# A change to a kernel

A Trainium2 kernel in Tile. Each change is traced through the code before it is run; then its result is given, and at the end why.

## The inputs

From the reference program:

~~~python
D_MODEL = 1024
BATCH = 1
SEQ = 2048
DEPTH = 1
D_INNER = D_MODEL
HEAD_DIM = 64
N_HEADS = D_INNER // HEAD_DIM
N_MIXERS = 2
GRID_W = 64
NA_ROWS = 8
NA_COLS = 16
NA_QBLOCK = 16
NA_KBLOCK = NA_QBLOCK + NA_COLS
DIL_PAIRS = ((128, 1), (512, 4), (2048, 16))
N_DIL_GROUPS = len(DIL_PAIRS)
RMS_EPS = 1e-6
NEG_INF = -1e30
kernel_name = "hybrid_natten_dilated_encoder"
_drawn_inputs = setup_inputs
def setup_inputs(seed: int = 0) -> dict:
    key = jax.random.key(seed)
    ks = jax.random.split(key, 10)
    f32 = jnp.float32
    n_in_a = 4 * D_INNER
    n_in_b = (3 * N_DIL_GROUPS + 1) * D_INNER
    return {
        "x": jax.random.normal(ks[0], (BATCH, SEQ, D_MODEL), f32),
        "norm_0": 1.0 + 0.02 * jax.random.normal(ks[1], (D_MODEL,), f32),
        "w_in_0": jax.random.normal(ks[2], (D_MODEL, n_in_a), f32) * D_MODEL ** -0.5,
        "rpb_0": 0.02 * jax.random.normal(ks[3], (N_HEADS, 2 * NA_ROWS - 1, 2 * NA_COLS - 1), f32),
        "w_out_0": jax.random.normal(ks[4], (D_INNER, D_MODEL), f32) * D_INNER ** -0.5,
        "norm_1": 1.0 + 0.02 * jax.random.normal(ks[5], (D_MODEL,), f32),
        "w_in_1": jax.random.normal(ks[6], (D_MODEL, n_in_b), f32) * D_MODEL ** -0.5,
        "w_out_1": jax.random.normal(ks[7], (D_INNER, D_MODEL), f32) * D_INNER ** -0.5,
        "norm_f": 1.0 + 0.02 * jax.random.normal(ks[8], (D_MODEL,), f32),
    }
def setup_inputs(seed=0):
    import zlib
    import numpy as np
    out = dict(_drawn_inputs(seed))
    spreads = {}
    factors = {'norm_0': 8.0, 'rpb_0': 24.106, 'norm_f': 8.985}
    for name, (base, spread) in spreads.items():
        noise = np.random.default_rng([zlib.crc32(name.encode()), seed]).standard_normal(out[name].shape)
        drawn = base * np.exp(spread * noise) if base else spread * noise
        out[name] = __import__('jax').numpy.asarray(drawn.astype(out[name].dtype))
    for name, factor in factors.items():
        out[name] = (out[name] * factor).astype(out[name].dtype)
    return out
~~~

## The kernel

This version passes the check below. Parts that the changes do not touch are left out, as marked.

~~~python
from contextlib import ExitStack
import numpy as np
import concourse.bass as bass
import concourse.tile as tile
from concourse import mybir
from concourse._compat import with_exitstack
from concourse.masks import make_identity
F32 = mybir.dt.float32
F32R = mybir.dt.float32r
BF16 = mybir.dt.bfloat16
I32 = mybir.dt.int32
AF = mybir.ActivationFunctionType
# ... lines 13 to 15 left out
S, D, H, HD = 2048, 1024, 16, 64
# ... lines 17 to 27 left out
PLAIN = 6
# ... lines 29 to 35 left out
MASK_ALL = sum(sum(n) for n in MASK_N[:2])
LAST_ALL = sum(MASK_N[2])
KINDS = {"q": 0, "k": 4, "v": 8, "g": 12}
def mask_table():
    out = []
    for t, (u0, u1) in enumerate(TYPE_ROWS):
        T = (0, 1, 3)[t]
        for c, (v0, v1) in enumerate(TYPE_COLS):
            C = (0, 1, 3)[c]
# ... lines 45 to 59 left out
def build(ctx, tc, x, xr, xt, wg, rpb, last, w_out, n0, nf, masks, out):
# ... lines 61 to 76 left out
    qp = pool("qp", 2)
    vp = pool("vp", 2)
    vhalf = []
    def vh(shape, dt, nm):
# ... lines 81 to 84 left out
    sp = pool("sp", 2)
    xp = pool("xp", 8)
    mkp = pool("mkp", 1)
    pt = pool("pt", 1)
    mp = pool("mp", 10)
    ep = pool("ep", 2)
# ... lines 91 to 93 left out
    lp = pool("lp", 1)
# ... lines 95 to 103 left out
    for _ in range(8):
# ... lines 105 to 115 left out
    def rsqrt(y, m, n):
# ... lines 117 to 120 left out
        for _ in range(3):
# ... lines 122 to 132 left out
    def load_item(it):
# ... lines 134 to 138 left out
        elif kind == "w":
# ... lines 140 to 142 left out
    def use_item(it):
# ... lines 144 to 149 left out
        elif kind == "w":
# ... lines 151 to 252 left out
    def consume(n, asked=False, turn=False):
        for _ in range(n):
# ... lines 255 to 284 left out
    def must(*keys):
        assert all(k in written for k in keys), keys
        for n in range(len(later) - 1, -1, -1):
            if later[n][1] in keys:
                for _ in range(n + 1):
# ... lines 290 to 295 left out
    def give(kind, hp, c, t, bank_=False):
# ... lines 297 to 300 left out
        to, at = (lambda o: lay(kind, o), of(kind, t)) if bank_ else (lambda o: o, t)
        if kind == "g":
            sg = ev([128, 512], F32, "sg")
            nc.scalar.activation(to(sg), at, AF.Tanh, scale=0.5)
            nc.vector.scalar_tensor_tensor(to(sg), to(sg), 1.0, at, op0=OP.add, op1=OP.mult)
            store(("g", hp, c), 12, lambda: nc.sync.dma_start(sgd[hp][:, s], sg))
            return
        if bank_:
            t = ev([128, 512], F32, kind)
            nc.scalar.activation(to(t), at, AF.Copy, scale=HD ** -0.5 if kind == "q" else 1.0)
        elif kind == "q":
# ... lines 312 to 337 left out
    order7 = (1, 6, 2, 7, 5, 4, 3)
    uses = {1: ("A11", "B11"), 2: ("A12", "B21"), 3: ("S4", "B22"), 4: ("A22", "T4"),
            5: ("S1", "T1"), 6: ("S2", "T2"), 7: ("S3", "T3")}
    quarter = {"A11": 0, "A12": 1, "A21": 2, "A22": 3}
    def seven_products(us, c0, X1, also):
        seq = [(n, P) for n in range(len(us)) for P in order7]
        last = len(us) - 1
        A, F, B, U = {}, {}, {}, {}
        made = [0]
        def load_w(n, f):
            A[n, f] = raw([128, 512], F32, "raw")
            k, j = us[n]
            b = 512 * quarter[f]
            nc.sync.dma_start(A[n, f], wg[KINDS[k] + j, :, b:b + 512])
        def form(n, P):
            src = A[n, uses[P][0]]
# ... lines 354 to 356 left out
        def sum_(n, f):
            a, b, o = {"S1": ("A21", "A22", OP.add), "S2": ("S1", "A11", OP.subtract),
                       "S3": ("A11", "A21", OP.subtract), "S4": ("A12", "S2", OP.subtract)}[f]
            A[n, f] = xp([128, 512], F32, "s") if f in ("S1", "S2") else A[n, {"S3": "A21", "S4": "A12"}[f]]
            nc.vector.tensor_tensor(A[n, f], A[n, a], A[n, b], o)
# ... lines 362 to 374 left out
        def keep(n):
            kind = us[n][0]
            U[n, 1] = ep([128, 512], F32, "p1")
            nc.scalar.activation(lay(kind, U[n, 1]), of(kind, B[n, 1]), AF.Copy)
        def add(n, i, P):
            kind = us[n][0]
            U[n, i] = xp([128, 512], F32, "u")
            nc.vector.tensor_tensor(lay(kind, U[n, i]), of(kind, B[n, P]), lay(kind, U[n, 1]), OP.add)
# ... lines 383 to 389 left out
        def ahead(i, lead=6):
            n, j = divmod(i, 7)
            if j == 5 and n + 2 <= last:
                for f in ("A21", "A22", "A11"):
                    load_w(n + 2, f)
            if j == 0 and n + 1 <= last:
                load_w(n + 1, "A12")
            while made[0] < len(seq) and made[0] <= i + lead:
                form(*seq[made[0]])
                made[0] += 1
            f = {0: "S1", 1: "S2", 2: "S3", 4: "S4"}.get(j)
            if f and n + 1 <= last:
                sum_(n + 1, f)
        def run():
            then = []
            for i, (n, P) in enumerate(seq):
# ... lines 406 to 410 left out
                elif P == 6:
                    add(n, "2", 6)
                elif P == 2:
# ... lines 414 to 417 left out
                elif P == 7:
                    add(n, "3", 7)
                elif P == 5:
                    out_(n, 1, c0 + 1, 5, U[n, "3"], then)
                elif P == 4:
                    out_(n, 1, c0, 4, U[n, 1], then)
                elif P == 3:
                    out_(n, 0, c0 + 1, 3, U[n, "2"], then)
# ... lines 426 to 454 left out
    def split_v(u, a, b, ks=(0, 1), by=None, fresh=True):
        t = VR[u, a, b].rearrange("p (k c) -> p k c", c=256)
        if ks[0] == 0 and (a == 0 if by is None else a == 1) and fresh:
# ... lines 458 to 486 left out
    def stage_one():
        us = [("k", j) for j in range(4)] + [(k, j) for j in range(4) for k in "qg"]
        X1 = {f: [(xs([128, 512], F32R, "h"), xs([128, 512], F32R, "l")) for _ in range(4)]
              for f in ("B12", "B11", "B21", "B22")}
        spot = mkp([128, 3, 512], F32, "spot")
        land = {f: [p([128, n], F32, "land")[:, :512] for _ in range(4)]
                for f, p, n in (("x22", xp, 512), ("x11", vh, 512))}
        land["x12"] = [kp([128, 960], F32, "land")[:, :512] for _ in range(2)] + [xp([128, 512], F32, "land") for _ in range(2)]
        sixth = sixths()
        land["x21"] = [spot[:, k] for k in range(3)] + [lp([128, 512], F32, "land")]
        slots = [(mp, 512)] * 8 + [(sp, 512)] * 2 + sixth[:2] + [(vh, 512)] * 4
        slots += sixth[2:] + [(mp, 512)] * 2 + [(qp, 512)] * 2
        def load(f, k):
            load_x(0, f, k, land[f][k])
        def split(f, t, k, scale=None):
            if f == "T1":
                X1.setdefault(f, []).append((xs([128, 512], F32R, "h"), xs([128, 512], F32R, "l")))
            elif f[0] == "T":
# ... lines 505 to 507 left out
        def load_rows(*hs):
            for t, j in hs:
                rows_in[t, j] = mp([128, 512], F32, "row")
# ... lines 511 to 514 left out
        def also(n, i):
# ... lines 516 to 519 left out
            if m < 8 and i == 2:
                more_rows[m] = xp([128, 512], F32, "row"), xp([128, 512], F32, "row")
# ... lines 522 to 532 left out
            if (n, i) == (-3, 5):
                spot2 = mkp([128, 3, 512], F32, "spot")
                L2["x11"] = [spot2[:, k] for k in range(3)] + [lp([128, 512], F32, "land")]
                for k in range(4):
                    load_x(2, "x11", k, L2["x11"][k])
            if (n, i) == (-2, 2):
                L2["x21"] = [xp([128, 512], F32, "land") for _ in range(4)]
# ... lines 540 to 546 left out
            if n == 0:
                if i == 0:
                    for a, b in ((0, 0), (1, 0), (0, 1)):
                        load_v0(0, a, b)
                    X2["B11"] = [(xs([128, 512], F32R, "h"), xs([128, 512], F32R, "l")) for _ in range(4)]
                    for k in (0, 1):
                        split_to(*X2["B11"][k], L2["x11"][k], None)
                elif i == 1:
                    for a, b in ((1, 1), (0, 2), (1, 2)):
                        load_v0(0, a, b)
                    for k in (2, 3):
                        split_to(*X2["B11"][k], L2["x11"][k], None)
                    split_v(0, 0, 0)
                    split_v(0, 1, 0)
                elif i == 2:
                    X2["B21"] = [(xs([128, 512], F32R, "h"), xs([128, 512], F32R, "l")) for _ in range(4)]
                    split_v(0, 0, 1)
                elif i == 3:
                    split_v(0, 1, 1)
                    L2["x12"] = [vh([128, 512], F32, "land") for _ in range(4)]
# ... lines 567 to 570 left out
                elif i in (4, 5):
                    for k in (0, 1) if i == 4 else (2, 3):
                        split_to(*X2["B21"][k], L2["x21"][k], None)
# ... lines 574 to 581 left out
        load_x(0, "x11", 0, land["x11"][0], parts_[0])
        nc.scalar.activation(onesr, ones, AF.Copy)
        load_v0(0, 1, 0, cols=parts_[0])
        load_x(0, "x11", 0, land["x11"][0], parts_[1])
# ... lines 586 to 588 left out
        for b in (1, 2, 3):
            for j in range(2):
                for a in range(2):
                    if b == 1:
                        load_v0(0, a, b, cols=parts_[j])
                    elif j == 0:
# ... lines 595 to 602 left out
        for k in range(NK):
            if k == 0:
                for h in range(2):
                    if h == 0:
                        split_v(0, 1, 0, (0,), nc.vector)
                    split_to(*(t[:, parts_[h]] for t in X1["B11"][0]), land["x11"][0][:, parts_[h]], gain("x11", 0))
                    if h == 0:
                        split_v(0, 0, 0, (0,), fresh=False)
                    values_of(X1, 0, (2 * h, 2 * h + 1), (0,))
                continue
            elif k == 1:
                split_v(0, 0, 0, (1,))
                split_v(0, 1, 0, (1,))
            elif k in (2, 3):
                split_v(0, 0, 1, (k - 2,))
                split_v(0, 1, 1, (k - 2,))
            elif k % 2 == 0:
# ... lines 620 to 622 left out
            split("B" + f[1:], land[f][k % 4], k % 4, f)
            values_of(X1, 0, (0, 1, 2, 3), (k,))
        for k in range(4):
            split("B12", land["x12"][k], k, "x12")
# ... lines 627 to 631 left out
        for k in range(4):
            split("B22", land["x22"][k], k, "x22")
# ... lines 634 to 655 left out
        for k in range(4):
            y = ev([128, 512], F32, "y")
            a, b, c = land["x11"][k], land["x12"][k], land["x22"][k]
# ... lines 659 to 668 left out
        def t4():
            for k in range(4):
                d = land["x21"][k]
                nc.vector.scalar_tensor_tensor(d, d, gain("x21", k), land["x11"][k], op0=OP.mult, op1=OP.subtract)
        def some(f, x, *ks):
            return lambda: [split(f, land[x][k], k) for k in ks]
        def slot(*is_):
            return lambda: [ahead(i, -1) for i in is_]
        def t1(*ks):
            return lambda: [split("T1", land["x12"][k], k, "x11") for k in ks]
        v = lambda t: lambda: evac_v(1, t, ps[t])
        tile_v(4, some("T2", "x11", 0, 1, 2, 3))
        tile_v(5, v(4), t4, slot(-9), some("T3", "x22", 0, 1))
        tile_v(6, v(5), some("T3", "x22", 2, 3), slot(-8, -7))
# ... lines 683 to 698 left out
    def stage_two():
        x12, x11, x21 = L2["x12"], L2["x11"], L2["x21"]
        x22 = [xp([128, 512], F32, "land") for _ in range(4)]
        sixth = sixths()
        for k in range(4):
            load_x(2, "x22", k, x22[k])
        slots = {"T2": [(mp, 512)] * 8,
                 "T3": [(sp, 512)] * 2 + sixth[:5] + [(lp, 512)],
                 "T4": [(vh, 512)] * 4 + [(mp, 512)] * 2 + [sixth[5], (qp, 512)]}
        def also(n, i):
            if n == 0:
                if i == 0:
                    load_ahead()
                    load_e(0, 0, xp)[0]()
                elif i == 1:
                    load_e(0, 0, xp)[1]()
                    load_masks()
                elif i == 2:
                    for f in load_e(order[1][0], 0, homes=accs):
# ... lines 718 to 735 left out
        def block(f, x, *ks):
            def g():
                if f not in X2:
                    X2[f] = [(xs([128, 512], F32R, "h"), xs([128, 512], F32R, "l")) for _ in range(4)]
# ... lines 740 to 769 left out
        def t1(*ks):
            def g():
                for k in ks:
                    split_to(*X2["B12"][k], x12[k], None)
                X2["T1"] = X2["B12"]
            return g
        pair(0, (8, 9), both(w(0, 3), lambda: spread_rstd(3)), both(lw(1, 0), block("B12", x12, 0, 1)), block("B12", x12, 2, 3),
             block("B22", x22, 0, 1))
        pair(0, (10, 11), both(v(0, 8, 9), block("B22", x22, 2, 3)), t123(0), t123(1), lw(1, 1))
# ... lines 779 to 782 left out
        pair(1, (14,), both(v(1, 13), form("T3", x22, 0)), form("T3", x22, 1))
        pair(1, (15,), both(v(1, 14), lambda: ahead(-9, -1)), form("T3", x22, 2), form("T3", x22, 3))
# ... lines 785 to 789 left out
        for k in range(4):
            hh[k, 2], hl[k, 2] = X2["B11"][k]
            hh[k, 3], hl[k, 3] = X2["B12"][k]
            hh[4 + k, 2], hl[4 + k, 2] = X2["B21"][k]
            hh[4 + k, 3], hl[4 + k, 3] = X2["B22"][k]
# ... lines 795 to 814 left out
    KT, VT, QT, EM, SG, E = {}, {}, {}, {}, {}, {}
# ... lines 816 to 833 left out
    def load_q(p, T):
        must(("q", p, T))
        def queries():
            QT[p, T] = qp([128, 512], F32, "q")
# ... lines 838 to 845 left out
    def load_sg(p, T):
        must(("g", p, T))
        SG[p, T] = sp([128, 512], F32, "sgt")
        nc.sync.dma_start(SG[p, T], sgd[p][:, T * 512:T * 512 + 512])
    def load_e(p, ty, pool_=None, homes=None):
        r0, r1 = (4, 15) if ty == 0 else (0, 15)
        def rows(s):
            t = (homes[s] if homes else (pool_ or ep)([128, 512], F32, "e"))[:, :480]
            E[p, s] = t.rearrange("p (u v) -> p u v", v=32)
            nc.sync.dma_start(t[:, r0 * 32:r1 * 32], rpb[2 * p + s][:, r0 * 32:r1 * 32])
        return [lambda: rows(0), lambda: rows(1)]
    def bias(p, ty, cty):
# ... lines 858 to 861 left out
        for s in range(2):
            t = mp([128, 512], F32, "em")[:, :n]
            EM[p, ty, cty, s] = t
            (nc.gpsimd if attending[0] or not s else nc.vector).tensor_tensor(
                sh(t), E[p, s][:, u0 + 4:u1 + 4, v0 + 8:v1 + 8].rearrange("p u (s v) -> p s u v", v=8), sh(MK[0][:, m0:m0 + n]), OP.add)
    def load_last(p):
        if p % 2:
            ts = [mp([128, 512], F32, "em") for _ in range(6)]
        else:
            m = mkp([128, 1536], F32, "em")
            e = [ep([128, 512], F32, "em") for _ in range(2)]
            ts = [m[:, :288], m[:, 288:576], m[:, 576:960], m[:, 960:1344], e[0], e[1]]
        fs = []
        at = 0
        for cty, n in enumerate(MASK_N[2]):
            for s in range(2):
                EM[p, 2, cty, s] = t = ts.pop(0)[:, :n]
                fs.append(lambda t=t, a=at, n=n, s=s: nc.sync.dma_start(t, last[2 * p + s, :, a:a + n]))
            at += n
        return fs
    X, PT, O, ST = {}, {}, {}, {}
    def scores(i, between=None):
# ... lines 884 to 896 left out
        for j, (C, pst) in enumerate(got):
            n = (r1 - r0) * width(C)
            X[i, C] = [xp([128, 512], F32, f"x{s}")[:, :n] for s in range(2)]
# ... lines 900 to 923 left out
    def places(m):
        p, T = order[m]
        put, at = {}, [1024, 1024]
        for C in range(4):
# ... lines 928 to 932 left out
            for blk in part:
                for s in range(2):
                    h = blk[2] // 64
                    put[C, blk[0], s, h] = at[h]
                    at[h] += 64
        return put
    def turns(m):
# ... lines 940 to 949 left out
        for b in range(2):
# ... lines 951 to 965 left out
            for n in range(max(len(l) for l in lists)):
                for h in range(2):
                    if n < len(lists[h]):
                        o, C, s, at = lists[h][n]
                        q = slice(64 * h, 64 * h + 64)
                        nc.tensor.transpose(banks_[o // 512, h][:k, o % 512:o % 512 + 64], X[2 * m + b, C][s][q, at:at + k], ident[q, q])
# ... lines 972 to 974 left out
    def values(i):
# ... lines 976 to 983 left out
        for C in cs:
            X.pop((i, C))
            full, part = split(C)
            for b, (strip, _, q0, nq) in enumerate(full + part):
                for s in range(2):
                    h = slice(q0 // 64, (q0 + nq) // 64)
                    at = put[C, strip, s, h.start]
                    to = o[s * 64:s * 64 + 64, C * 128 + q0:C * 128 + q0 + nq]
                    nc.tensor.matmul(to.rearrange("d (h q) -> d h q", q=64) if nq > 64 else to,
                                     vt[:k, strip, s * 64:s * 64 + 64], t[:k, h, at:at + 64] if nq > 64 else t[:k, h.start, at:at + 64],
                                     start=b == 0, stop=b == len(full + part) - 1, skip_group_check=True)
        if cs[1] == 3:
            del VT[p, T]
            og = ev([128, 512], F32, "og")
            nc.vector.tensor_tensor(og, o, SG.pop((p, T)), OP.mult)
            def keep():
                nc.sync.dma_start(ogd[T][:, :, slot(T, p)], og.rearrange("p (i q) -> p i q", i=4))
                written.add(("og", p, T))
                stored_at[p, T] = clock[0]
            store(("og", p, T), 4, keep)
    late = {}
    def late_loads():
        for j in range(2):
            nc.sync.dma_start(accs[j], bass.AP(tensor=nf.tensor, offset=nf.offset + 512 * j,
                                               ap=[[0, 128], [1, 512]]))
            store(("nf", j), 36, lambda j=j: nc.scalar.activation(accs[j], accs[j], AF.Copy, scale=float(D) ** 0.5 * NF_SCALE))
        late["nf"] = accs
    RES, G, Y = {}, {}, {}
    tiles = S // 128
    def og_ready(n):
        T = n // 4
        return all(("og", p, T) in written and clock[0] - stored_at[p, T] >= 12 for p in range(NP))
    def load_og(n):
        T, i = divmod(n, 4)
        must(*[("og", p, T) for p in range(NP)])
        G[n] = t = wp([128, NK, 128], F32, "ograw")
        nc.sync.dma_start(t, ogd[T][:, i])
    def load_res(n, j):
        RES[n, j] = rbp([128, 512], F32, "xr")
        nc.sync.dma_start(RES[n, j], x[n * 128:n * 128 + 128, 512 * j:512 * j + 512])
    def split_og(n):
        t = G[n]
        state["event"] = clock[0]
        h, l = wp([128, NK, 128], F32R, "gh"), wp([128, NK, 128], F32R, "gl")
        for j in range(2):
            s = slice(4 * j, 4 * j + 4)
            nc.scalar.activation(h[:, s], t[:, s], AF.Copy)
            nc.vector.tensor_tensor(l[:, s], t[:, s], h[:, s].bitcast(F32), OP.subtract)
        G[n] = [(h[:, i], l[:, i]) for i in range(NK)]
    squared = [0]
    def add_rows(n, j, ps):
        xr = RES.pop((n, j))
        state["event"] = clock[0]
        if n not in Y:
            Y[n] = [None, None], tiny.tile([128, 8], F32, name="st3")
        y, st = (raw if j and n < 3 else ev)([128, 512], F32, "y"), Y[n][1]
        Y[n][0][j] = y
        if n == tiles - 1:
            cut = [slice(0, 256), slice(256, 512)] if j else [slice(0, 512)]
            for s in cut:
                nc.vector.tensor_tensor(y[:, s], ps[:, s], xr[:, s], OP.add)
            for k, s in enumerate(cut):
                to = st[:, (j if k == 0 else 5):(j if k == 0 else 5) + 1]
                nc.scalar.activation(xr[:, s], y[:, s], AF.Square, scale=0.5 ** 0.5, accum_out=to)
            if j == 0:
                nc.vector.tensor_scalar(st[:, 6:7], st[:, 0:1], 0.5 * D * EPS, None, op0=OP.add)
                nc.scalar.activation(st[:, 7:8], st[:, 6:7], AF.Sqrt)
            else:
                nc.vector.tensor_scalar(st[:, 7:8], st[:, 1:2], st[:, 6:7], None, op0=OP.add)
            w = ev([128, 512], F32, "yw")
            nc.vector.scalar_tensor_tensor(w, y, 0.5 ** 0.5 / NF_SCALE, late["nf"][j], op0=OP.mult, op1=OP.mult)
            Y[n][0][j] = w
            squared[0] += 1
            return
        nc.vector.tensor_tensor(y, ps, xr, OP.add)
        def square():
            nc.scalar.activation(xr, y, AF.Square, scale=0.5 ** 0.5, accum_out=st[:, j:j + 1])
            squared[0] += 1
        store(("y", n, j), 5, square)
    def finish(n):
        y, st = Y[n]
        h, r, a = st[:, 2:3], st[:, 3:4], st[:, 4:5]
        def root():
            if n == tiles - 1:
# ... lines 1068 to 1074 stand in the diff
                nc.vector.tensor_scalar(r, r, 0.5 ** 0.5 / NF_SCALE, None, op0=OP.mult)
                return
            nc.vector.tensor_scalar(h, st[:, 0:1], st[:, 1:2], 0.5 * D * EPS, op0=OP.add, op1=OP.add)
            nc.vector.tensor_scalar(a.bitcast(I32), h.bitcast(I32), 1, None, op0=OP.arith_shift_right)
            nc.vector.tensor_scalar(r.bitcast(I32), a.bitcast(I32), -1, 0x5EDFFFF9, op0=OP.mult, op1=OP.add)
            nc.vector.scalar_tensor_tensor(a, r, h, r, op0=OP.mult, op1=OP.mult)
            nc.vector.scalar_tensor_tensor(r, a, 0.5 * ROOT[1], r, op0=OP.subtract, op1=OP.mult)
            nc.vector.scalar_tensor_tensor(a, r, h, r, op0=OP.mult, op1=OP.mult)
            nc.vector.scalar_tensor_tensor(a, a, 10 / (3 * ROOT_K), a, op0=OP.subtract, op1=OP.mult)
            nc.vector.scalar_tensor_tensor(r, a, 5 / ROOT_K ** 2, r, op0=OP.add, op1=OP.mult)
        def scale():
            if n == tiles - 1:
                nc.scalar.activation(y[0], y[0], AF.Copy, scale=r)
                nc.vector.tensor_scalar(y[1], y[1], r, None, op0=OP.mult)
            else:
                for j in range(2):
                    nc.vector.scalar_tensor_tensor(y[j], y[j], r, late["nf"][j], op0=OP.mult, op1=OP.mult)
        def send():
            for j in range(2):
                (nc.scalar if n == tiles - 1 and j == 0 else nc.sync).dma_start(
                    out[n * 128:n * 128 + 128, 512 * j:512 * j + 512], y[j])
        if ended[0]:
            store(("y", n), 12, root)
            store(("y", n), 24, scale)
            store(("y", n), 44, send)
        else:
            roots.append((clock[0] + 8, n, root, scale, send))
    roots = []
    ended = [False]
    def run_roots(most=99):
        while roots and most and (roots[0][0] <= clock[0] or ended[0]):
            most -= 1
            _, n, root, scale, send = roots.pop(0)
            root()
            store(("y", n), 18, scale)
            store(("y", n), 36, send)
    turns_ = [(0, 0), (1, 0), (2, 0), (0, 1), (1, 1), (2, 1)] + [(n, j) for n in range(3, PLAIN) for j in range(2)]
    place = {}
    for k, (n, j) in enumerate(turns_):
        place.setdefault(n, k)
    ready = dict(loaded=2, split=1, res=RES_EARLY)
    def rows_due():
        n = ready["split"]
        return (n < ready["loaded"] and "turn" in ready and place[n] <= ready["turn"] + 3 and now() - late["loaded_at"][n] >= 40 \
                and sum(1 if hasattr(g, "rearrange") else 2 for g in G.values()) <= 6)
    def split_rows():
        n = ready["split"]
        if rows_due():
            split_og(n)
            ready["split"] += 1
            return True
    def outputs():
        loaded_at = late["loaded_at"] = {0: -1e9, 1: -1e9}
        def more_rows():
            load_res(*turns_[ready["res"]])
            ready["res"] += 1
        def ahead(k, i=0):
            n = ready["loaded"]
            if n < PLAIN and place[n] <= k + 4 and og_ready(n):
                load_og(n)
                loaded_at[n] = now()
                ready["loaded"] += 1
            if ready["res"] < min(squared[0] + RES_BUFS, k + 3, len(turns_)):
                more_rows()
            n = ready["split"]
            ready["turn"] = k
            if ended[0] and n < ready["loaded"] and place[n] <= k + 2 and now() - loaded_at[n] >= 28:
                split_og(n)
                ready["split"] += 1
        for k, (n, j) in enumerate(turns_):
            while n >= ready["loaded"]:
                ahead(k)
                if n >= ready["loaded"]:
                    yield None
            while n >= ready["split"]:
                split_og(ready["split"])
                ready["split"] += 1
            p = bank(512, "po")
            who = {slot(n // 4, q): q for q in range(NP)}
            for i in range(NK):
                gh, gl = G[n][i]
                q = who[i]
                while (q, j) not in woh:
                    consume(1, True)
                if k < 6 and i % 2 == 0:
                    consume(1)
                nc.tensor.matmul(p, gh, woh[q, j], start=(i == 0), stop=False)
                yield 1
                nc.tensor.matmul(p, gl, woh[q, j], start=False, stop=False)
                yield 1
                nc.tensor.matmul(p, gh, wol[q, j], start=False, stop=(i == NK - 1))
                yield 1
                ahead(k, i)
            while k >= ready["res"]:
                more_rows()
            add_rows(n, j, p)
            if j == 1:
                del G[n]
                finish(n)
    PAIRS = [(n, n + 1) for n in range(PLAIN, tiles - 2, 2)] + [(tiles - 1, tiles - 2)]
    A, F, B, U, R, T4 = {}, {}, {}, {}, {}, {}
    quarters = {"B11": (0, 0), "B12": (0, 1), "B21": (1, 0), "B22": (1, 1)}
    def load_quarter(f, k, to):
        r, c = quarters[f]
        R[f, k] = to
        nc.sync.dma_start(to, w_out[(4 * r + k) * 128:(4 * r + k + 1) * 128, c * 512:c * 512 + 512])
# ... lines 1181 to 1191 stand in the diff
            nc.gpsimd.tensor_tensor(R["B11", k], R["B12", k], R["B11", k], OP.subtract)
    def sums_T23(ks):
        for k in ks:
            nc.gpsimd.tensor_tensor(R["B12", k], R["B22", k], R["B12", k], OP.subtract)
            nc.gpsimd.tensor_tensor(R["B22", k], R["B22", k], R["B11", k], OP.subtract)
    def sum_T4():
        for k in range(4):
            nc.vector.tensor_tensor(R["B21", k], R["B21", k], R["B22", k], OP.subtract)
    TF = {}
    plain_of = {"B11": (0, 0), "B21": (1, 0), "B22": (1, 1)}
    def split_quarter(f, homes):
        src = {"T1": "B11", "T2": "B22", "T3": "B12", "T4": "B21"}[f]
        TF[f] = []
        for k in range(4):
            h, l = homes.pop(0), homes.pop(0)
            t, h, l = R[src, k], h() if callable(h) else h, l() if callable(l) else l
            nc.scalar.activation(h, t, AF.Copy)
            nc.vector.tensor_tensor(l, t, h.bitcast(F32), OP.subtract)
            TF[f].append((h, l))
    def fresh(p, n=512):
        return lambda: p([128, n], F32R, "t")[:, :512]
    def load_rows_of(m, f):
        n, half = PAIRS[m][int(f[1]) - 1], int(f[2]) - 1
        T, i = divmod(n, 4)
        must(*[("og", p, T) for p in range(NP) if slot(T, p) // 4 == half])
        A[m, f] = raw([128, 512], F32, "raw")
        nc.sync.dma_start(A[m, f].rearrange("p (k q) -> p k q", k=4), ogd[T][:, i, 4 * half:4 * half + 4])
    def form_rows(m, P):
        src = A[m, uses[P][0]]
        F[m, P] = t = wp([128, 2, 512], F32R, "f")
        nc.scalar.activation(t[:, 0], src, AF.Copy)
        nc.vector.tensor_tensor(t[:, 1], src, t[:, 0].bitcast(F32), OP.subtract)
# ... lines 1224 to 1231 stand in the diff
        nc.sync.dma_start(RES[n, k], x[n * 128:n * 128 + 128, 512 * k:512 * k + 512])
    def rows_product(m, P):
        n0, n1 = PAIRS[m]
        if P in (1, 6, 5):
            B[m, P] = bank(512, "py")
            for Q in {1: (2,), 6: (7, 4), 5: (3,)}[P]:
                B[m, Q] = B[m, P]
        t = F.pop((m, P))
        f = uses[P][1]
        for k in range(4):
            c = slice(k * 128, k * 128 + 128)
            xh, xl = TF[f][k]
            for i, (a, b) in enumerate(((0, xh), (0, xl), (1, xh))):
                nc.tensor.matmul(B[m, P], t[:, a, c], b, start=P in (1, 6, 5) and k == 0 and i == 0, stop=k == 3 and i == 2,
# ... lines 1246 to 1252 stand in the diff
        elif P in (6, 7):
            U[m, P] = xp([128, 512], F32, "u")
            nc.vector.tensor_tensor(U[m, P], B[m, P], U[m, 1], OP.add)
            to = (n0, 1) if P == 6 else (n1, 1)
            r = RES.pop(to)
            nc.gpsimd.tensor_tensor(U[m, P], U[m, P], r, OP.add)
            RES[to] = U[m, P]
            if P == 7:
                r = RES.pop((n1, 0))
                nc.gpsimd.tensor_tensor(U[m, 1], U[m, 1], r, OP.add)
                RES[n1, 0] = U[m, 1]
        elif P == 5:
            add_rows(n1, 1, B[m, 5])
        elif P == 4:
            add_rows(n1, 0, B[m, 4])
            finish(n1)
        else:
            add_rows(n0, 1, B[m, 3])
            finish(n0)
# ... lines 1272 to 1315 stand in the diff
                    for f, a in sorted(todo.pop(d), key=lambda e: e[0] is form_rows):
                        f(*a)
    cycles = len(order)
    dense, end_of_it = 16.5, 24
    amount = [dense] * 25
    first = 16
    amount[0] -= first / 2
    amount[1] += first
    for m in range(8, 24):
        amount[m] += 1.5 if m % 2 == 0 else -1.5
    calm_debt = 3
    amount += [(96 * (12 - len(units_two)) + 48 * PLAIN - sum(amount) - first - end_of_it) / (cycles - 25)] * (cycles - 25) + [end_of_it]
    fill = projections()
    outs = outputs()
    credit = [0.0]
    alive = [True]
    def feed(n, calm=0):
        credit[0] += n
        while credit[0] > 0 or credit[0] > -calm_debt and clock[0] - state["event"] < calm:
            if alive[0]:
                got = next(fill, None)
                if got is None:
                    alive[0] = False
                    continue
            else:
                got = next(outs, None)
                if got is None:
                    due(max(credit[0], 0.0))
                    credit[0] = min(credit[0], 0.0)
                    return
            credit[0] -= got
            due(got)
    def later_loads(fs, lag, step):
        for k, f in enumerate(fs):
            store(("load",), lag + k * step, f)
    def all_loads():
        while any(e[1][0] == "load" for e in later):
            later.pop(0)[2]()
    def next_sums(m):
        return next((n for n in range(m + 1, cycles) if order[n][1] < 2), None)
    def begin(m):
        all_loads()
        quiet[0] = False
# ... lines 1359 to 1369 stand in the diff
            nx = order[m + 1]
            later_loads([load_q(*nx), load_k(*nx)], 7, 5)
            if nx[1] == 3:
                later_loads(load_last(nx[0]), 3, 1.5)
        if m == 0:
            bias(0, 0, 2)
            tables(1, 0, 1)
    def tables(m, *ctys):
        p, T = order[m]
        for cty in ctys:
            bias(p, ROW_TYPE[T], cty)
    pair_steps = range(10, 24, 2)
    stage_one()
    stage_two()
    attending[0] = True
    for m in range(cycles + 1):
        a = amount[m] - 8
        begin(m)
        feed(8)
        if m:
            due_here = []
            quiet[0] = True
            if a < 12 and m > 8 and m % 2:
                normalise(2 * m - 1, True, lambda: due_here.append(split_rows() or consume(1, turn=True)))
# ... lines 1394 to 1402 stand in the diff
                run_roots(1)
            for k in range(3):
                if m == 1 and k == 2:
                    pass
                elif a > 12 or not any(due_here) and (k < 1 or k < 2 and m > 8 and m % 2 == 0):
                    got = split_rows()
                    due_here.append(got)
                    if not got:
                        consume(1, turn=True)
                    elif a < 12 and m % 2 == 0 and len(items) - state["used"] == 8:
                        feed(a * 0.2)
                        consume(1, turn=True)
                feed(a * 0.2)
        else:
# ... lines 1417 to 1422 stand in the diff
            first_sums = m + 2 if m + 2 in pair_steps else m + 1 if sums and m + 1 not in pair_steps else None
            if first_sums:
                after = tiny.tile([128, 12], F32, name="st")
                nc.gpsimd.tensor_scalar(after[:88, 0:1], PT[m - 1][:88, 1, 0:1], ones[:88, 0:1], 1.0, op0=OP.mult, op1=OP.mult)
                tables(first_sums, 0, 1)
# ... lines 1428 to 1436 stand in the diff
            if m == 0:
                feed(first)
            scores(2 * m + 1, lambda: normalise(2 * m))
            if m == 0:
                consume(2, turn=True)
# ... lines 1442 to 1447 stand in the diff
                for f in load_e(order[n][0], ROW_TYPE[order[n][1]], homes=accs if n >= 8 and n % 4 == 0 else None):
                    f()
        if m == 20:
            late_loads()
    ended[0] = quiet[0] = True
# ... lines 1453 to 1460 stand in the diff
    import concourse.bacc as _bacc
    import ml_dtypes
    from concourse.bass_utils import run_bass_kernel_spmd as _run
    x = np.asarray(inputs["x"]).reshape(S, D)
    xp = x.reshape(4, 8, 8, 8, D).transpose(0, 2, 1, 3, 4).reshape(S, D)
    xc = x.reshape(ROWS, 8, 8, D).transpose(0, 2, 1, 3).reshape(S, D)
    pad = np.zeros((H, RPB_ROWS, RPB_W), np.asarray(inputs["rpb_0"]).dtype)
    pad[:, 6:6 + 2 * KH - 1, :2 * KW - 1] = np.asarray(inputs["rpb_0"])
    pad = pad.reshape(H, -1)
    spread = np.stack([pad[:, (9 - r) * RPB_W + 7 - c:][:, :480] for h in range(0, 16, 8) for r in range(8) for c in range(h, h + 8)],
                      axis=1)
    masks = mask_table()
    u0, u1 = TYPE_ROWS[2]
    last, at = [], MASK_ALL
    for (v0, v1), n in zip(TYPE_COLS, MASK_N[2]):
        t = spread.reshape(H, 128, 15, 32)[:, :, u0 + 4:u1 + 4, v0 + 8:v1 + 8]
        t = t.reshape(H, 128, u1 - u0, (v1 - v0) // 8, 8).transpose(0, 1, 3, 2, 4).reshape(H, 128, n)
        last.append(np.where(masks[:, at:at + n] == 0, t, np.float32(NEG)))
        at += n
    w = np.asarray(inputs["w_in_0"]).reshape(NK, 128, NU, 256).transpose(2, 1, 0, 3)
    wg = np.array([w[u] if KINDS["v"] <= u < KINDS["g"] else w[u].reshape(128, NK, 2, 128).transpose(0, 2, 1, 3).reshape(128, NK, 256)
                   for u in range(NU)]).reshape(NU, 128, 2 * D)
    arrays = {
        "x": np.ascontiguousarray(xp),
        "xr": np.ascontiguousarray(xc),
        "xt": np.ascontiguousarray(xc.T),
        "wg": np.ascontiguousarray(wg),
        "rpb": np.ascontiguousarray(spread),
        "last": np.ascontiguousarray(np.concatenate(last, axis=2)),
        "w_out": np.ascontiguousarray(np.asarray(inputs["w_out_0"])),
        "n0": np.ascontiguousarray(np.asarray(inputs["norm_0"]).reshape(NK, 128).T),
        "nf": np.ascontiguousarray(np.asarray(inputs["norm_f"])),
        "masks": masks[:, :MASK_ALL].astype(ml_dtypes.bfloat16),
    }
    nc = _bacc.Bacc("TRN2", target_bir_lowering=False, num_devices=1, dynamic_dma_scratch_size=2048)
    args = [nc.dram_tensor(f"in_{n}_dram", a.shape, mybir.dt.from_np(a.dtype), kind="ExternalInput").ap()
            for n, a in arrays.items()]
    args.append(nc.dram_tensor("out_0_dram", (S, D), F32, kind="ExternalOutput").ap())
    with tile.TileContext(nc) as tc:
        build(tc, *args)
    r = _run(nc, [{f"in_{n}_dram": a for n, a in arrays.items()}], core_ids=[0])
    y = r.results[0]["out_0_dram"].reshape(4, 8, 8, 8, D).transpose(0, 2, 1, 3, 4)
    return np.ascontiguousarray(y).reshape(1, S, D)
~~~

## The check

Each version is built for the chip and then run in the instruction-level simulator with its race detector on. The run must end, and the outputs must be finite and agree with the reference within bounds. A version can fail by a data race, a semaphore race, a deadlock, NaN or inf, wrong values, a read of memory that it has not written, or a refusal by the build. The simulator fills memory that was never written with NaN and refuses most reads of bytes that still belong to an earlier tile. Tile gives a tile its slot at its first write; tiles of one tag take their slots in the order in which the code first writes them, while other ready work may be reordered; a deadlock over slots is found when the kernel is built.

## Change 1, to the kernel above

~~~diff
--- before.py
+++ after.py
@@ -1068,7 +1068,7 @@
                 nc.scalar.activation(h, st[:, 5:6], AF.Sqrt, bias=st[:, 7:8], scale=1.0)
                 nc.vector.reciprocal(r, h)
                 return
-            if ended[0]:
+            if n >= PLAIN:
                 nc.vector.tensor_scalar(h, st[:, 0:1], st[:, 1:2], 0.5 * D * EPS, op0=OP.add, op1=OP.add)
                 nc.scalar.activation(h, h, AF.Sqrt)
                 nc.vector.reciprocal(r, h)
@@ -1181,11 +1181,11 @@
     def land_first():
         spot = mkp([128, 3, 512], F32, "land")
         homes = [spot[:, i] for i in range(3)] + [kp([128, 960], F32, "land")[:, :512]]
-        homes += [mp([128, 512], F32, "land") for _ in range(4)] + [qp([128, 512], F32, "land"), sp([128, 512], F32, "land")]
-        which = [(f, k) for f in ("B12", "B11") for k in range(4)] + [("B22", 0), ("B22", 1)]
+        homes += [mp([128, 512], F32, "land") for _ in range(4)] + [p([128, 512], F32, "land") for p in (qp, sp, lp)]
+        which = [(f, k) for f in ("B12", "B11") for k in range(4)] + [("B22", k) for k in range(3)]
         return [lambda w=w, h=h: load_quarter(*w, h) for w, h in zip(which, homes)]
     def land_rest():
-        for w in [("B22", 2), ("B22", 3)] + [("B21", k) for k in range(4)]:
+        for w in [("B22", 3)] + [("B21", k) for k in range(4)]:
             load_quarter(*w, mp([128, 512], F32, "land"))
     def sum_T1():
         for k in range(4):
@@ -1224,8 +1224,8 @@
     def sum_rows(m, f):
         a, b, o = {"S1": ("A21", "A22", OP.add), "S2": ("S1", "A11", OP.subtract),
                    "S3": ("A11", "A21", OP.subtract), "S4": ("A12", "S2", OP.subtract)}[f]
-        A[m, f] = xp([128, 512], F32, "s") if f in ("S1", "S2") else A[m, {"S3": "A21", "S4": "A12"}[f]]
-        nc.gpsimd.tensor_tensor(A[m, f], A[m, a], A[m, b], o)
+        A[m, f] = xp([128, 512], F32, "s") if f in ("S1", "S2") else A[m, {"S3": "A21", "S4": "S2"}[f]]
+        nc.vector.tensor_tensor(A[m, f], A[m, a], A[m, b], o)
     def load_rest_of(m, j, k):
         n = PAIRS[m][j]
         RES[n, k] = (qp if (j, k) == (1, 0) else rbp)([128, 512], F32, "xr")
@@ -1246,7 +1246,7 @@
                                  skip_group_check=True)
                 due(1)
         if P == 1:
-            U[m, 1] = ep([128, 512], F32, "p1")
+            U[m, 1] = (xp if m == 2 else ep)([128, 512], F32, "p1")
             nc.scalar.activation(U[m, 1], B[m, 1], AF.Copy)
         elif P == 2:
             add_rows(n0, 0, B[m, 2])
@@ -1272,44 +1272,42 @@
     def rows_by_seven():
         for f, (r, c) in plain_of.items():
             TF[f] = [(woh[4 * r + k, c], wol[4 * r + k, c]) for k in range(4)]
-        seq = [(0, 1), (1, 1), (0, 2), (1, 2)] + [(m, P) for m in (0, 1) for P in order7 if P not in (1, 2)]
-        seq += [(m, P) for m in range(2, len(PAIRS)) for P in order7]
+        E = 3 if PLAIN <= 6 else 2
+        seq = [(m, P) for P in (1, 2) for m in range(E)] + [(m, P) for m in range(E) for P in order7 if P not in (1, 2)]
+        seq += [(m, P) for m in range(E, len(PAIRS)) for P in order7]
         at = {s: i for i, s in enumerate(seq)}
         todo = {}
         def on(i, f, *a):
             todo.setdefault(i, []).append((f, a))
         for i, s in enumerate(seq):
-            if i >= 4:
+            if i >= 2 * E:
                 on(i - 3, form_rows, *s)
         for m in range(len(PAIRS)):
-            s = at[m, 6] if m < 2 else at[m, 1]
-            first = s - (5 if m == 1 else 7)
-            if m:
-                if m == 1:
-                    names = ((first, "A21"), (first, "A22"))
-                else:
-                    names = ((first, "A21"), (first, "A22"), (first + 2, "A11"), (first + 3, "A12"))
-                for i, f in names:
-                    on(i, load_rows_of, m, f)
-                for i, f in ((2, "S1"), (2, "S2"), (2, "S3"), (3, "S4")) if m == 1 else ((4, "S1"), (4, "S2"), (5, "S3"), (7, "S4")):
-                    on(first + i, sum_rows, m, f)
-            for d, j, k in ((-2, 0, 1), (-2, 0, 0), (-1, 1, 1), (0, 1, 0)):
-                if m > 1:
-                    on(s + d, load_rest_of, m, j, k)
-                elif (j, k) != (0, 0) and (m, j, k) != (0, 0, 1):
-                    on(s + d, load_rest_of, m, j, k)
-        for f in ("S1", "S2", "S3", "S4"):
-            sum_rows(0, f)
-        sum_T4()
+            s = at[m, 6] - (m >= E)
+            loads = {0: (), 1: ((-7, "A21"), (-6, "A22")), 2: ((-7, "A21"), (-6, "A22"), (-6, "A11"), (-6, "A12"))}
+            for d, f in loads.get(m, ((-7, "A21"), (-7, "A22"), (-6, "A11"), (-4, "A12"))):
+                on(s + d, load_rows_of, m, f)
+            for d, f in ((-4, "S1"), (-4, "S2"), (-3 if m < E else -2, "S3"), (-2 if m < E else -1, "S4")):
+                on(s + d, sum_rows, m, f)
+            rest = ((-3, 1, 0), (-2, 0, 1), (-1, 1, 1)) if m == 0 else ((-3, 1, 0), (-3, 0, 1), (-2, 1, 1)) if m < E else                 ((-2, 0, 1), (-2, 0, 0), (-1, 1, 0), (0, 1, 1))
+            for d, j, k in rest:
+                on(s + d, load_rest_of, m, j, k)
+        for f in ("A21", "A22"):
+            load_rows_of(0, f)
+        for m in range(E):
+            load_rest_of(m, 0, 0)
         split_quarter("T2", [a[k, 1] for k in range(4) for a in (woh, wol)])
         sixth = sixths()
-        split_quarter("T3", [fresh(lp)] + [fresh(vh)] * 2 + [fresh(sp)] + sixth[:4])
         for i, (m, P) in enumerate(seq):
             rows_product(m, P)
             if i == 0:
+                split_quarter("T3", [fresh(lp)] + [fresh(vh)] * 2 + [fresh(sp)] + sixth[:4])
+            if i == 3:
                 spot = mkp([128, 3, 512], F32R, "t1")
                 split_quarter("T1", [spot[:, j] for j in range(3)] + [fresh(kp, 960)] + sixth[4:6] + [fresh(vh)] * 2)
             if i == 1:
+                sum_T4()
+            if i == 5:
                 split_quarter("T4", [fresh(mp)] * 6 + [fresh(kp, 960), fresh(mp)])
             for d in sorted(todo):
                 if d <= i:
@@ -1359,11 +1357,10 @@
         if m >= 1:
             later_loads([lambda: load_sg(*order[m - 1])], 1, 0)
         if m == cycles - 1:
-            later_loads(land_first(), 1, 0.7)
+            later_loads([lambda: [f() for f in land_first()]], 1.5, 0)
+            later_loads([lambda f=f, i=i: load_rows_of(i, f) for i in ((2, 0, 1) if PLAIN <= 6 else (0, 1)) for f in ("A11", "A12")], 10, 0.5)
         if m == cycles:
             later_loads([land_rest], 4, 0)
-            later_loads([lambda f=f, i=i: load_rows_of(i, f) for f in ("A11", "A12") for i in range(2)], 6, 0.5)
-            later_loads([lambda f=f: load_rows_of(0, f) for f in ("A21", "A22")], 10, 0.5)
         if m < cycles:
             later_loads([lambda: load_v(*order[m])], 4, 0)
         if m + 1 < cycles:
@@ -1394,9 +1391,7 @@
             else:
                 normalise(2 * m - 1, True)
             if m == cycles:
-                sum_T1()
-                sums_T23(range(2))
-                sums_T23(range(2, 4))
+                sums_T23(range(1, 4))
             if a > 12:
                 run_roots()
             elif not rows_due():
@@ -1417,6 +1412,9 @@
             feed(a * 0.6)
         quiet[0] = False
         feed(a * 0.4, 8 if a > 12 else 4)
+        if m == cycles:
+            for n in range(3 if PLAIN <= 6 else 2):
+                form_rows(n, 1)
         sums = next_sums(m) == m + 1
         if m:
             turns(m - 1)
@@ -1428,9 +1426,11 @@
         if m == cycles:
             all_loads()
             feed(6)
-            for s in ((0, 1), (1, 1), (0, 2), (1, 2)):
-                form_rows(*s)
+            for n in range(3 if PLAIN <= 6 else 2):
+                form_rows(n, 2)
         else:
+            if m == cycles - 1:
+                sum_T1()
             scores(2 * m)
             if sums:
                 tables(m + 1, 2)
@@ -1442,6 +1442,8 @@
         if m:
             values(2 * m - 2)
             values(2 * m - 1)
+        if m == cycles - 1:
+            sums_T23((0,))
         runs[0] += 1
         for n in range(2, 24):
             if n < 8 and m == n - 2 or n == 8 and m == 5 or n in pair_steps and m == n - 3:
@@ -1453,8 +1455,6 @@
     store(("roots",), 8, run_roots)
     while next(outs, 0) != 0:
         due(1)
-    for e in ((0, 0, 0), (1, 0, 0), (0, 0, 1)):
-        load_rest_of(*e)
     rows_by_seven()
     due(1e9)
 def kernel(**inputs):
~~~

### Trace

1. The hunks in order.
 - `finish`: the Sqrt path is chosen by `n >= PLAIN`, not `ended[0]`.
 - `land_first`: an eleventh home from `lp`, which takes `("B22", 2)`; `land_rest` shrinks to five `mp` tiles.
 - `sum_rows`: Vector instead of GpSimd, and S4 lands in S2's tile instead of A12's.
 - `rows_product`: `U[2, 1]` comes from `xp`.
 - `rows_by_seven`: three pairs are interleaved, with new offsets; the splits of T3, T1, T4 and `sum_T4` move between products.
 - `begin`: all first landings at once at lag 1.5, six raw row loads in step 31.
 - Main loop: `sum_T1` and `sums_T23((0,))` move to step 31, `sums_T23(range(1, 4))` stays in step 32, and `form_rows` runs for three pairs there.
 - End: the three `load_rest_of` calls leave.

2. Root path. Can a plain tile that finishes after `ended[0]` get the wrong scale? It now takes the shift-and-multiply root that plain tiles took before the end, on the same `st` columns. Rows n of 6 and up only reach `finish` from `rows_by_seven`, after the end, so they keep Sqrt. The shared `scale` multiplies by `late["nf"][j]` either way. Closed.

3. Sequence with PLAIN=6. PAIRS is (6,7), (8,9), (10,11), (12,13), (15,14) and E=3. Indices: (0,1)=0, (1,1)=1, (2,1)=2, (0,2)=3, (1,2)=4, (2,2)=5, (0,6)=6, (0,7)=7, (0,5)=8, (0,4)=9, (0,3)=10, (1,6)=11, (2,6)=16, (3,1)=21, (3,6)=22, (4,1)=28. Every product from index 6 on is formed after product i-3; the first six are formed in step 32.

4. Does S4 destroy S2 before its reader? S2's reader is `form_rows(m, 6)`. For m=0, S1 and S2 come at 2, S3 and form 6 at 3, S4 at 4. For m=1: 7, 8, 9. For m=2: 12, 13, 14. For m=3, s=21: S2 at 17, form 6 at 19, S4 at 20. For m=4: 24, 26, 27. Form 6 always precedes S4 in code, and within one index the sort puts forms last. The output pattern equals the second input exactly, so each element is read at the place it is written.

5. A12 now survives: `form_rows(3, 2)` is at 20, the index of S4(3), and the sort puts it after S4. The old S4 would have overwritten it; the new one leaves A12 intact. S3 still lands in A21, whose other reader S1 is earlier. Right operands throughout.

6. Are all raw rows present at their reads? Step 31 loads A11 and A12 of pairs 2, 0, 1; A21 and A22 of pair 0 precede the loop. Pair 1 loads A21 at 4 and A22 at 5, sums at 7. Pair 2 loads A21 at 9, then A22, A11, A12 at 10, sums at 12, so A11 and A12 are fetched a second time for the sums. Pair 3 loads at 14, 14, 15, 17; S2 at 17 needs A21, A22 and A11, and S4 needs A12 at 20. Pair 4 is the same seven later.

7. Raw slots: the `raw` count is in left-out lines. The old start held six rows: A11, A12 of two pairs and A21, A22 of pair 0. With six, A21(0) and A22(0) take the places of A11(2) and A12(2), whose first readers, forms (2,1) and (2,2), precede them. A21(1) at 4 follows S3(0) at 3; A22(1) at 5 follows S4(0) at 4; A21(2) at 9 follows S3(1) at 8; A22(2) at 10 follows S4(1) at 9. A11(3) at 15 follows form (2,7) at 14, and A12(3) at 17 follows form (2,4) at 16. No reader of an older tile stands behind its successor.

8. Do the raw loads in step 31 meet `must` too early? They need T=1 and T=2 of every p. `order` is left out, but `load_e` runs only for n below 24 and T=3 uses `load_last`, which points to T=3 filling steps 24 to 31. The `og` data of T=1 and T=2 would then be stored well before.

9. Sums of the quarters. `sum_T1` needs B11 and B12, landed at lag 1.5, and step 31 has fed 8 or more. `sums_T23((0,))` needs B22,0, in the same landing. Step 32 uses B22,1 and B22,2 from the first landing and B22,3 from lag 4, behind `feed(8)`. T1 uses the old B12 before T3 rewrites it: the order T1, then T3/T2 holds for every k.

10. Slot of `lp` (one slot). `R["B22", 2]` sits there, and `split_quarter("T3", [fresh(lp)] ...)` follows product 0, while `sum_T4` follows product 1 and still reads `R["B22", 2]`. Is this a cycle? T3's first ScalarE copy waits for the release, which waits for `sum_T4` k=2. That sum writes in place into B21, needs no new slot, and reads nothing of T3 or of any product. It is ready work that may be placed ahead of the blocked Vector subtraction. There is a backward wait but no ring.

11. Other homes. T2 overwrites `woh[k, 1]` for k below 4, read by plain outputs that are finished and absent from `plain_of`. T1's `mkp` spot at i=3 follows T3's reading of B12 at i=0. For T4 the ten `mp` slots hold B21's four at i=5; six are free, and seven are wanted while each split frees a B21. First uses: T2 at 6, T3 at 7, T1 at 8, T4 at 9, all later than their splits.

12. `wp`: six forms are held before product 0, where four were. The guard `<= 6` with a split adding two suggests about eight slots. By then only tile 5's gh and gl should remain: 6+2=8. The count is left out, so this stays a possible risk.

13. RES and outputs. `(m,0,0)` for three pairs is loaded first; `(0,0,1)` comes after product 3 consumed the first, `(0,1,1)` after product 4. Each later key is loaded before its pop: pair 3 gets (0,1) and (0,0) at 19, (1,0) at 20, (1,1) at 21. `ev` holds three y tiles early, and up to five before pair 0's second row is sent; its size is left out. `xp` holds U[2,1], S tiles and u tiles, under eight.

14. PSUM: three banks open for P=1, each continued by P=2 without a start. The ScalarE copy into U lies between them in program order and Tile serializes it against the bank. Pairs use separate tiles, so no start flag clears another pair's bits; the Trainium skill's PSUM page ties a clear to the bank and quadrants written.

15. Weighing: the offsets fit one another closely, and the values hold. The riskiest new access is T3's claim on `lp` before `sum_T4`'s read of B22,2, closed by the in-place `nc.vector.tensor_tensor(R["B21", k], R["B21", k], R["B22", k], OP.subtract)`, which depends on nothing in T3. What remains is a slot deadlock through `wp`, `ev` or that reordering. A pass is expected.

Verdict before the run: it passes the check (chance of passing: 77 in 100).

### Result

The version deadlocked.

~~~text
DeadlockException: Deadlock detected!
Tile t_11127 (needed by I-11129, InstActivation from kernel.py::1208) is waiting for a slot of tag 'lp' of pool 'lp' (bufs=1); all of that tag's slots are held by land_10725.
If the tiles on a line above must be live at the same time, raise bufs= for their tag or give some of them another tag.
  line 1499, in kernel: with tile.TileContext(nc) as tc:
~~~

## Trying a fix

The message names a ScalarE activation at line 1208, `nc.scalar.activation(h, t, AF.Copy)` in `split_quarter`: I-11129 needs tile t_11127, and pool `lp` has one slot, held by land_10725. The change made `lp` the eleventh home of `land_first`, so that landing is `R["B22", 2]`. Its last reader is `sum_T4`, at k=2. The change runs `split_quarter("T3", ...)`, whose first home is `fresh(lp)`, at i == 0, but `sum_T4` only at i == 1. The new tile is thus requested before the last read of the old one. Step 10 saw this backward wait and relied on the sum being placed ahead, which the build did not do. The repair must put that read before the request. Moving `sum_T4` in front of the T3 split does so and keeps the new home and the late splits.

~~~diff
--- before.py
+++ after.py
@@ -1302,10 +1302,9 @@
             rows_product(m, P)
             if i == 0:
+                sum_T4()
                 split_quarter("T3", [fresh(lp)] + [fresh(vh)] * 2 + [fresh(sp)] + sixth[:4])
             if i == 3:
                 spot = mkp([128, 3, 512], F32R, "t1")
                 split_quarter("T1", [spot[:, j] for j in range(3)] + [fresh(kp, 960)] + sixth[4:6] + [fresh(vh)] * 2)
-            if i == 1:
-                sum_T4()
             if i == 5:
                 split_quarter("T4", [fresh(mp)] * 6 + [fresh(kp, 960), fresh(mp)])
~~~

All reads of `R["B22", 2]`, by the T2 split and `sum_T4`, now precede the first write of the T3 tile in `lp`, so the slot can be released. The operands are unchanged: `sum_T4` still follows the T2 and T3 sums and precedes the T4 split. It claims no tile. The remaining risk is a second deadlock hidden by this one, in `wp`, `rbp` or `ev`, whose counts are left out. A pass is more likely than not. Chance of passing: 80 in 100.

The patched version passed the check.

The pass confirms that a slot conflict between `lp` claim and `sum_T4` read was the fault; it was not run on a chip. The patch cures it with only the order the slot needs, and gives up running `sum_T4` after product 1. It also puts the read of `R["B22", 1]`, landed in `sp`, ahead of `fresh(sp)`. The forecast's "All reads of `R["B22", 2]`, by the T2 split and `sum_T4`" omits `sums_T23`, which reads it in step 32. Its "The repair must put that read before the request" is too strong: another home for one of the two tiles would also have ended this wait in `lp`, though none was tried.

## Why change 1 failed

The message gives `lp` one slot, and Tile releases a slot only after all accessors of the old tile. So with one slot, every reader of the old tile should stand before the new tile's first write. In the kernel before change 1 these lines were safe twice over: `sum_T4()` preceded the T3 split, and `("B22", 2)` was landed in `mp`.

On a chip. The build stops while the instructions are being ordered, so no program exists and nothing reaches a chip.

The trace in hindsight. Step 10 named the exact pair, then closed it wrongly: "It is ready work that may be placed ahead of the blocked Vector subtraction." Nothing printed showed that the scheduler would lift `sum_T4` over the blocked work. Step 15 repeated this as the line that closes the risk. The patched version no longer depends on it.

Step 13 is one product early for pair 0: with s=6, `((-3, 1, 0), (-2, 0, 1), (-1, 1, 1))` loads `(0,1,0)` at 3, `(0,0,1)` at 4 and `(0,1,1)` at 5, so the last two come after products 4 and 5. Its count of "up to five" y tiles is one short: three come from products 3 to 5, two from products 8 and 9, and `add_rows(n0, 1, B[m, 3])` after product 10 makes a sixth, while the send of pair 0's second row has a lag of 44 from product 9 and a product makes only twelve `due(1)` calls. Step 7 left the reloads of A11(2) and A12(2) at 10 out of its slot walk. None of these bears on the result, and the patched version leaves all three places as they were.

To carry over. When a change lands a tile in a tag that later code claims again while all of its slots are held, or moves a reader of such a tile, check that every reader of the tile that must give up its slot stands in the code before the new tile's first write. A reader behind that write is a risk that the build decides, and with one slot the tile in question is the one just before. Do not close the case on the scheduler being allowed to move the reader ahead.
